# A change to a kernel

A Trainium2 kernel in raw Bass. Each change is traced through the code before it is run; then its result is given, and at the end why.

## The inputs

From the reference program:

~~~python
D_MODEL = 1024
BATCH = 1
SEQ = 256
DEPTH = 2
N_EVEN = (DEPTH + 1) // 2
N_ODD = DEPTH // 2
HEAD_DIM = 64
CONV_W = 3
A_W = D_MODEL // 2
B_W = D_MODEL - A_W
POOL_WINDOWS = (2, 4, 8, 16)
N_POOL = len(POOL_WINDOWS)
POOL_G = B_W // N_POOL
EV_IN_W = 3 * A_W + B_W
MIX_W = A_W + B_W
H_FOX = D_MODEL // (2 * HEAD_DIM)
H_MOBA = D_MODEL // (2 * HEAD_DIM)
H_ATT = H_FOX + H_MOBA
ATT_W = H_ATT * HEAD_DIM
OD_IN_W = 3 * ATT_W + H_FOX
ATTN_SCALE = HEAD_DIM ** -0.5
FOX_Q_BLOCK = 128
MOBA_BLOCK = 256
MOBA_TOPK = 3
MOBA_Q_CHUNK = 32
T5_BUCKETS = 32
T5_MAX_DIST = 128
FORGET_BIAS_INIT = 2.0
D_FF = 2816
RMS_EPS = 1e-6
GRID_W = 64
CTX_LEN = 256
N_MIXERS = 2
N_A = (DEPTH + 1) // 2
N_B = DEPTH // 2
MLA_HEADS = 8
QK_NOPE = 128
QK_ROPE = 64
V_DIM = 128
QK_DIM = QK_NOPE + QK_ROPE
Q_LORA = 384
KV_LORA = 256
ROPE_THETA = 10000.0
Q_BLOCK = 128
GM_CHUNK = 128
GM_GROUPS = 8
GM_HALF = 2 * D_MODEL
GM_GROUP_DIM = GM_HALF // GM_GROUPS
FFN_HIDDEN = 4 * D_MODEL
N_MOD = 6
def setup_inputs(seed=0):
    out = dict(first_inputs(seed))
    for name, value in second_inputs(seed + 1).items():
        if name != "x":
            out[name + "_2"] = value
    return out
def setup_inputs(seed=0):
    import zlib
    import numpy as np
    out = dict(_drawn_inputs(seed))
    spreads = {}
    factors = {'ffn_conv_b': 7.127,
     'ctx_2': 3.587,
     'norm_mix_g_2': 3.264,
     'mla_q_a_norm_2': 8.0,
     'mla_kv_a_norm_2': 8.0,
     'mla_q_norm_2': 8.0,
     'mla_k_norm_2': 8.0,
     'gm_ln_g_2': 5.544,
     'gm_ln_b_2': 24.295,
     'gm_bs_2': 5.722,
     'norm_ffn_g_2': 4.521}
    for name, (base, spread) in spreads.items():
        noise = np.random.default_rng([zlib.crc32(name.encode()), seed]).standard_normal(out[name].shape)
        drawn = base * np.exp(spread * noise) if base else spread * noise
        out[name] = jnp.asarray(drawn.astype(out[name].dtype))
    for name, factor in factors.items():
        out[name] = (out[name] * factor).astype(out[name].dtype)
    return out
~~~

## The kernel

This version passes the check below. Parts that the changes do not touch are left out, as marked.

~~~python
from contextlib import ExitStack
import concourse.bass as bass
from concourse import mybir
F32 = mybir.dt.float32
F32R = mybir.dt.float32r
ALU = mybir.AluOpType
ACT = mybir.ActivationFunctionType
AX = mybir.AxisListType
P = 128
S = 256
TT = S // P
D = 1024
KB = D // P
FF = 2816
FFB = FF // P
HID = 4096
GMH = 2048
EPS = 1e-6
SLOTS = 4
SLOT_W = 2048
HD = 64
HEADS = 16
FOX = 8
MH = 8
NOPE, ROPE, VD = 128, 64, 128
QKD = NOPE + ROPE
QL, KVL = 384, 256
# ... lines 28 to 36 left out
ROW = {}
# ... lines 38 to 43 left out
class Aff:
    def __init__(self, c, reg=None, k=0):
        self.c, self.reg, self.k = c, reg, k
    def __add__(self, n):
        return Aff(self.c + n, self.reg, self.k)
    def __sub__(self, n):
        return self + (-n)
    def __mul__(self, n):
        return Aff(self.c * n, self.reg, self.k * n)
def val(x):
    if not isinstance(x, Aff):
        return x
    return x.c if x.reg is None else x.reg * x.k + x.c
def build(nc, I, out):
    ctx = ExitStack()
    with ctx:
        def sb(name, shape, dt=F32):
            return ctx.enter_context(nc.sbuf_tensor(name, shape, dt))
        def sem(name):
            return ctx.enter_context(nc.semaphore(name))
# ... lines 64 to 70 stand in the diff
        acc = sb("acc", [P, 5, 1024])
        work = sb("work", [P, 7424])
        cst = sb("cst", [P, C_ALL])
# ... lines 74 to 79 left out
        wf = sb("wf", [P, KB, 8])
        zf = sb("zf", [P, 5, 16])
        rs = sb("rs", [P, 40])
# ... lines 83 to 89 stand in the diff
        causal = cst[:, C_MASK:C_MASK + P]
# ... lines 91 to 94 left out
        def wk(a, n):
            return work[:, a:a + n]
        hs = wk(0, 2048).rearrange("p (t d) -> p t d", t=TT)
        xf = wk(4096, 2048).rearrange("p (k t) -> p k t", k=KB)
        xn_hi3 = xn_hi[:, :].rearrange("p (k t) -> p k t", k=KB)
        xn_lo3 = xn_lo[:, :].rearrange("p (k t) -> p k t", k=KB)
# ... lines 101 to 104 left out
            return vec[:, c:c + 1]
# ... lines 106 to 111 stand in the diff
            v = kview(w)
            return lambda j: v[:, :, bass.ds(val(j * stride + c0), n)]
# ... lines 114 to 120 left out
        def add(src, kb, n, at=0):
# ... lines 122 to 130 left out
        T_POOL = len(width)
# ... lines 132 to 154 left out
        R_STEPS = HID // 256
# ... lines 156 to 172 left out
        T_QK = len(width)
# ... lines 174 to 180 left out
        T_ODO = len(width)
# ... lines 182 to 191 left out
        T_HEAD = len(width)
# ... lines 193 to 207 left out
        GM_STEPS = GMH // 256
        T_GM = add_paired(f_src(gm_w), t_src(I["gm_w_out_2"][0], 2), GM_STEPS)
        T_RELU1 = add_paired(*relu_sources(1), R_STEPS, I["ffn_w1_2"][1])
        N_TILES = len(width)
# ... lines 212 to 222 stand in the diff
        spare = width[T_HEAD]
# ... lines 224 to 226 left out
        la_qst = w_hi[s_r][:, spare + 512:spare + 768]
# ... lines 228 to 233 stand in the diff
        U_FFN1 = U_FFN0 + 16
        U_BC1 = U_FFN1 + 32
        U_RELU0 = U_BC1 + 3
        U_BC2 = U_RELU0 + 32
        U_GM = U_BC2 + 5
        U_RELU1 = U_GM + 8
        U_BC3 = U_RELU1 + 8
        stage = wk(6144, ROW_TILES * P).rearrange("p (r c) -> p r c", r=ROW_TILES)
        row_pieces, at = [], 0
        for name, n in ROWS:
            src = I[name]
            if name.endswith(("q_norm_2", "k_norm_2")):
                src = src[0:1, 0:P]
            else:
                while len(src.shape) > 1:
                    src = src.rearrange("a b -> (a b)") if len(src.shape) == 2 else src.rearrange("a b c -> (a b c)")
                src = src.rearrange("(r c) -> r c", c=P)
# ... lines 251 to 256 left out
        hi_done, lo_done, w_used = sem("hi_done"), sem("lo_done"), sem("w_used")
        side_full = [sem(f"side_full{i}") for i in range(SLOTS)]
        side_used = sem("side_used")
        in_h = [sem(f"in_h{t}") for t in range(TT)]
        part_hi, part_lo = sem("part_hi"), sem("part_lo")
        in_rows_b = sem("in_rows_b")
        first_rows = [x for x in row_pieces if x[0] == 0]
        later_rows = [x for x in row_pieces if x[0]]
        in_cst, in_rows, in_small = sem("in_cst"), sem("in_rows"), sem("in_small")
        vec_ps, vec_ready, cs_ready = sem("vec_ps"), sem("vec_ready"), sem("cs_ready")
        rb_ready, half_ready, rows_ps, rows_sb, rows_out = sem("rb_ready"), sem("half_ready"), sem("rows_ps"), sem("rows_sb"), sem("rows_out")
        bias_in, ctx_in = sem("bias_in"), sem("ctx_in")
        h_ready, sq_done, rstd_ready = sem("h_ready"), sem("sq_done"), sem("rstd_ready")
        hs_ready, xt_ps, xf_ready = sem("hs_ready"), sem("xt_ps"), sem("xf_ready")
        xn_ready = sem("xn_ready")
        fold_done, sel_ready, ada_ps, mod_ready = sem("fold_done"), sem("sel_ready"), sem("ada_ps"), sem("mod_ready")
        all_out = sem("all_out")
# ... lines 274 to 285 stand in the diff
                   "head_kv", "kqlo", "values", "a_rstd", "kn", "qpe", "kq_ps", "kq", "s_ps", "max", "exp", "p", "t_ps", "pt_a", "pt_d",
                   "o_ps", "ohi", "a_ready")
        GM = group("gm", "v", "sq", "rstd", "norm", "ws_in", "ws_ps", "ws", "bs_in", "u", "vs", "m_ps",
# ... lines 289 to 311 left out
        HEAD = {n: k for k, n in enumerate(["ev", "ffn0", "od", "ffn1", "relu0", "relu1"])}
# ... lines 313 to 329 left out
        def f_at(j, steps):
            if j < 3:
                return j
            return 2 * j - 1 if j < steps - 1 else 2 * j - 2
# ... lines 334 to 421 left out
        def _(act):
            def split(t):
                t = t if isinstance(t, Aff) else Aff(t)
                if t.c >= N_TILES:
                    return
                s, w = t.c % SLOTS, width[t.c]
                act.wait_ge(raw_full[s], val(Aff(landed[t.c], t.reg, t.k * 16 // SLOTS)))
                if t.c >= SLOTS:
                    act.wait_ge(w_used, val(t - (SLOTS - 1)))
                nc.scalar.activation(w_hi[s][:, 0:w], raw[s][:, 0:w], ACT.Copy).then_inc(hi_done, 1)
# ... lines 432 to 485 left out
            def head_copy(name, tile):
                k = HEAD[name]
                act.wait_ge(head_t, k + 1)
                nc.scalar.activation(wk(0, 512), ps[0][:, :], ACT.Copy).then_inc(head_cp, 1)
                act.wait_ge(w_used, tile + 2)
# ... lines 491 to 496 stand in the diff
                nc.scalar.activation(w_hi[t % SLOTS][:, 0:w], raw[t % SLOTS][:, 0:w], ACT.Copy).then_inc(part_hi, 1)
                nc.scalar.activation(w_hi[t % SLOTS][:, w:2 * w], raw[t % SLOTS][:, w:2 * w], ACT.Copy).then_inc(hi_done, 1)
# ... lines 499 to 588 left out
            norm("od", lambda b: col("mix_norm_g", 8 + b), late=(T_QK + 2, T_QK + 3))
# ... lines 590 to 600 stand in the diff
                if j == 3:
# ... lines 602 to 606 left out
            def at_exp(i):
                act.wait_ge(AT["max"], 2 * i + 2)
                s, c = at_sb[i % 4], 32 + 4 * (i % 4)
                src = s if i < FOX else at_bank(i)
# ... lines 611 to 760 left out
            split(T_WO + 4)
# ... lines 762 to 777 stand in the diff
                        split(f + 4)
# ... lines 779 to 791 stand in the diff
            norm("gm", lambda b: mod[:, 24 + b:25 + b], lambda b: mod[:, 16 + b:17 + b], late=(T_GMV + 2, T_GMV + 3))
            gm_v = wk(0, 4096).rearrange("p (t d) -> p t d", t=TT)
            for c in range(4):
                act.wait_ge(w_used, T_GMV + 2 * c + 2)
                for t in range(TT):
# ... lines 797 to 808 stand in the diff
                c = 512 * gm_slot(j)
                nc.scalar.activation(a_hi[:, c:c + 512], gm_t[par], ACT.Copy).then_inc(GM["ahi"], 1)
                if j < 2 or j == GM_STEPS - 1:
# ... lines 812 to 814 left out
            act.wait_ge(GM["ws"], 2)
# ... lines 816 to 848 left out
        la_kpe = acc[:, 2, 0:KT * ROPE].rearrange("p (t d) -> p t d", t=KT)
        la_rot = acc[:, 2, 256:256 + TT * ROPE].rearrange("p (t d) -> p t d", t=TT)
# ... lines 851 to 857 stand in the diff
        @block.vector
        def _(dve):
# ... lines 860 to 864 left out
            def split(t):
                t = t if isinstance(t, Aff) else Aff(t)
                if t.c >= N_TILES:
                    return
                s, w = t.c % SLOTS, width[t.c]
# ... lines 870 to 875 stand in the diff
                    c = RCOL[name] + t
                    nc.vector.tensor_scalar(hs[:, t, :], src[:, t, :], rstd[:, c:c + 1], None, ALU.mult).then_inc(hs_ready, 1)
# ... lines 878 to 917 left out
            def ada(s, slot, kb, also=None):
                s = s if isinstance(s, Aff) else Aff(s)
                tile = side[:, s.c % SLOTS, :]
                dve.wait_ge(side_full[s.c % SLOTS], val(Aff(16 * (s.c // SLOTS + 1), s.reg, s.k * 4)))
                if kb.reg is None and kb.c == 0:
                    if also is not None:
                        nc.vector.tensor_scalar(acc[:, also, :], tile, cs[:, 8:9], None, ALU.mult)
                    nc.vector.tensor_scalar(acc[:, slot, :], tile, cs[:, 0:1], None, ALU.mult).then_inc(side_used, 1)
                    return
                if also is not None:
                    nc.vector.scalar_tensor_tensor(acc[:, also, :], tile, cs[:, bass.ds(val(kb + 8), 1)], acc[:, also, :],
                                                   ALU.mult, ALU.add)
                nc.vector.scalar_tensor_tensor(acc[:, slot, :], tile, cs[:, bass.ds(val(kb), 1)], acc[:, slot, :],
                                               ALU.mult, ALU.add).then_inc(side_used, 1)
# ... lines 932 to 942 left out
            def shift_cols(dst, sums, layer, comp):
                return nc.vector.tensor_tensor(mod[:, dst:dst + 8], sums, bias_cols(layer, comp), ALU.add)
            def gain_cols(dst, sums, layer, comp, g):
                chain(shift_cols(dst, sums, layer, comp))
                return nc.vector.scalar_tensor_tensor(mod[:, dst:dst + 8], mod[:, dst:dst + 8], 1.0, g, ALU.add, ALU.mult)
# ... lines 948 to 1016 left out
                nc.vector.tensor_tensor(a_lo[:, c], ev_y, a_hi[:, c].bitcast(F32), ALU.subtract).then_inc(EV["a_ready"], 1)
# ... lines 1018 to 1045 left out
                    nc.vector.tensor_tensor(f_p, ps[bank + 1][:, :], f_s, ALU.mult).then_inc(g["prod"], 1)
# ... lines 1047 to 1049 left out
                    nc.vector.tensor_tensor(a_lo[:, c], f_p, a_hi[:, c].bitcast(F32), ALU.subtract).then_inc(g["a_ready"], 1)
# ... lines 1051 to 1100 left out
            def at_scores(i):
                dve.wait_ge(AT["s_ps"], i + 1)
                s, bank = at_sb[i % 4], at_bank(i)
                if i < FOX:
                    f = [zf[:, 4, 8 * t + i:8 * t + i + 1] for t in range(TT)]
                    nc.vector.scalar_tensor_tensor(s[:, 0:P], bank[:, 0:P], f[0], causal, ALU.add, ALU.add).then_inc(AT["s_sb"], 1)
                    nc.vector.tensor_scalar(s[:, P:2 * P], bank[:, P:2 * P], f[1], None, ALU.add).then_inc(AT["s_sb"], 1)
# ... lines 1108 to 1115 left out
            boundary("od", late=(T_QK + 2, T_QK + 3))
# ... lines 1117 to 1122 stand in the diff
                nc.vector.tensor_tensor(zf[:, 0, 8 * t:8 * t + 8], ps[7][:, 8 * t:8 * t + 8], bf[:, :], ALU.add).then_inc(AT["z"], 1)
            dve.wait_ge(AT["z"], 2)
            chain(nc.vector.tensor_scalar(zf[:, 2, :], zf[:, 0, :], 0.0, None, ALU.min))
# ... lines 1126 to 1143 stand in the diff
            dve.wait_ge(rows_out, 16)
            for i in range(4):
                at_scores(i)
            dve.wait_ge(ada_ps, 1)
# ... lines 1148 to 1152 left out
            gain_cols(24, sums[:, 8:16], 0, 1, g_mix).then_inc(mod_ready, 1)
# ... lines 1154 to 1329 left out
            boundary("relu0", acc[:, 0, :], bank0=0, late=(T_RELU0 + 2, T_RELU0 + 3))
            g_mix1 = vec[:, ROW["norm_mix_g_2"] + 8:ROW["norm_mix_g_2"] + 16]
# ... lines 1332 to 1357 stand in the diff
                    step(Aff(j), j % 2, Aff(base + j), 2 if j == 2 else 0, Aff(0) if j == 2 else None)
# ... lines 1359 to 1363 left out
                for j in range(3 if n else 9, R_STEPS):
                    step(Aff(j), j % 2, Aff(base + f_at(j, R_STEPS)), 0 if j == 14 else 1, Aff(j - 2) if j <= 9 else None)
                    if n == 0 and 9 < j < 13:
                        fold((0, 1, 3)[j - 10], wk(0, 1024), wk(1024 + 32 * (j - 10), 32), 3 if j == 12 else None)
# ... lines 1368 to 1375 stand in the diff
                for t in range(TT):
                    dve.wait_ge(GM["v"], 2 * c + t + 1)
                    at = 40 + 24 * t + 6 * c
                    nc.vector.bn_stats(st[:, at:at + 6], gm_v[:, t, 512 * c:512 * c + 512]).then_inc(GM["sq"], 1)
# ... lines 1380 to 1382 left out
            dve.wait_ge(GM["ws_ps"], 1)
            for c in range(2):
                nc.vector.tensor_copy(gm_wst[:, 512 * c:512 * c + 512], ps[6 + c][:, :]).then_inc(GM["ws"], 1)
# ... lines 1386 to 1395 left out
            def gm_norm(q):
                vv = [gm_v[:, t, 512 * q:512 * q + 512] for t in range(TT)]
                units = [U_BC2 + 1 + 2 * (q // 2) + m for m in range(2)]
# ... lines 1399 to 1403 left out
                if q % 2:
                    last.then_inc(side_used, 1)
                    dve.wait_ge(side_used, units[0] + 1)
# ... lines 1407 to 1410 left out
                if q % 2:
                    last.then_inc(side_used, 1)
                    dve.wait_ge(side_used, units[1] + 1)
# ... lines 1414 to 1416 left out
            def gm_slice(j):
# ... lines 1418 to 1423 stand in the diff
                    .then_inc(GM["t"], 1)
                if j + 1 < GM_STEPS:
                    gm_slice(j + 1)
                if 2 <= j < GM_STEPS - 1:
# ... lines 1428 to 1434 stand in the diff
                if j == GM_STEPS - 1:
                    fold(0, acc[:, 1, :], wk(6656, 32), 4)
                if j < 2 or j == GM_STEPS - 1:
                    split(f + 4)
                if 3 <= j < 6:
                    for kb in range(3 * j - 9, min(3 * j - 6, KB)):
                        if kb:
                            dve.wait_ge(side_used, U_GM + kb)
# ... lines 1443 to 1453 stand in the diff
            gm_step(2)
# ... lines 1455 to 1459 left out
            def relu1_mods():
                dve.wait_ge(ada_ps, 7)
                gain_cols(40, ps[3][:, 0:8], 1, 4, g_ffn1).then_inc(mod_ready, 1)
# ... lines 1463 to 1468 left out
        def _(pe):
            def parts(s, c, n):
                return w_hi[s][:, c:c + n], w_lo[s][:, c:c + n]
            def f_tile(t, bank, fresh=None, mid=None):
                t = t if isinstance(t, Aff) else Aff(t)
                pe.wait_ge(lo_done, val(t + 1))
                for b in range(2):
                    o = ps[bank][:, b * S:b * S + S]
                    if b and mid is not None:
                        mid()
                    for k in range(KB):
                        if fresh is not None and b == 0 and k % 2 == 0:
                            pe.wait_ge(xn_ready, XN[fresh] + k // 2 + 1)
                        hi, lo = parts(t.c % SLOTS, k * 256 + b * P, P)
# ... lines 1483 to 1488 stand in the diff
                pe.wait_ge(lo_done, val(t + 1))
                cuts = [(c, min(512, n - c)) for c in range(0, n, 512)]
                for m, k in enumerate(blocks):
                    for tt in range(TT):
                        xh, xl = (y[:, k, tt * P:tt * P + P] for y in x)
                        begin, end = first and m == 0, last and m == len(blocks) - 1
# ... lines 1495 to 1504 left out
            def t_half(tiles, tt, bank, n, x, fresh=None, mid=None, free=True):
                for i, (t, blocks) in enumerate(tiles):
                    if tt == 0:
                        pe.wait_ge(lo_done, t + 1)
                    for m, k in enumerate(blocks):
                        if mid is not None and mid[0] == (i, m):
                            mid[1]()
                        if fresh is not None and k % 2 == 0:
                            pe.wait_ge(xn_ready, XN[fresh] + 4 * tt + k // 2 + 1)
                        xh, xl = (y[:, k, tt * P:tt * P + P] for y in x)
                        hi, lo = parts(t % SLOTS, m * n, n)
                        o = ps[bank][:, 0:n]
                        nc.tensor.matmul(o, xh, hi, start=i == 0 and m == 0, stop=False)
                        nc.tensor.matmul(o, xh, lo, start=False, stop=False)
                        last = nc.tensor.matmul(o, xl, hi, start=False, stop=i == len(tiles) - 1 and m == len(blocks) - 1)
                    if tt == 1 and free:
                        last.then_inc(w_used, 1)
                return last
# ... lines 1523 to 1555 left out
            def transposes(name, t):
                for c in range(2):
                    pe.wait_ge(hs_ready, HS[name] + 2 * t + c + 1)
                    for m in range(4):
                        b = 4 * c + m
                        last = nc.tensor.transpose(ps[bank_of(name, t, c)][:, m * P:m * P + P], hs[:, t, b * P:b * P + P], ident)
                    last.then_inc(xt_ps, 1)
# ... lines 1563 to 1596 left out
            def head_out(name):
                for tt in range(TT):
                    pe.wait_ge(head_cp, 2 * HEAD[name] + tt + 1)
                    for i in range(2):
                        for b in range(2):
                            c = 512 * tt + 256 * i + P * b
                            last = nc.tensor.transpose(ps[2 + i][:, b * S + tt * P:b * S + tt * P + P], wk(c, P), ident)
                last.then_inc(head_ps, 1)
            def fold_out(red, bank, c0=0):
                parts4 = red.rearrange("p (b m) -> p m b", m=4)
                n = parts4.shape[2]
                for m in range(4):
                    last = nc.tensor.matmul(ps[bank][32 * m:32 * m + 32, c0:c0 + n], sel, parts4[:, m, :], start=True, stop=True)
                return last
# ... lines 1611 to 1660 left out
            def gated(n, base, after):
# ... lines 1662 to 1690 left out
                pe.wait_ge(g["a_ready"], G_STEPS - 2)
                t_tile(base + 4 * G_STEPS - 6, (0, 1), False, False)
                if n == 1:
                    pe.wait_ge(g["prod"], G_STEPS)
                    norm("ctx")
                def ready(i):
                    pe.wait_ge(g["a_ready"], G_STEPS - 1 + i)
                t_tail([(base + 4 * G_STEPS - 5, (2, 3)), (base + 4 * G_STEPS - 4, (4, 5))], False, ready, after)
# ... lines 1699 to 1709 stand in the diff
                            last = nc.tensor.matmul(ps[7][:, 8 * t:8 * t + 8], xf[:, k, t * P:t * P + P], wf[:, k, :],
                                                    start=k == 0, stop=k == KB - 1)
# ... lines 1712 to 1721 left out
            def at_scores(i):
# ... lines 1723 to 1735 left out
                qk = [(at_bank(n), at_qk[HD * (n % 2):HD * (n % 2) + HD, n // 2, :], at_qk[HD * (n % 2):HD * (n % 2) + HD, 8 + n // 2, :])
# ... lines 1737 to 1758 left out
            def out_piece(tile, tt, blocks, begin=False, free=False):
                for m, k in blocks:
                    xh, xl = (y[:, k, tt * P:tt * P + P] for y in (a_hi3, a_lo3))
                    for x_part, w_part in ((xh, 0), (xh, 1), (xl, 0)):
                        for c in range(2):
                            w = parts(tile % SLOTS, m * D + 512 * c, 512)[w_part]
                            last = nc.tensor.matmul(ps[2 * tt + c][:, :], x_part, w,
# ... lines 1766 to 1776 stand in the diff
                if j == 1:
                    pe.wait_ge(sel_ready, 1)
                    pe.wait_ge(fold_done, 1)
                    pe.wait_ge(AT["s_sb"], 12)
                    fold_out(od_red, 3, 384).then_inc(ada_ps, 1)
            for i in range(0, HEADS, 2):
# ... lines 1783 to 1786 left out
                if i + 4 < HEADS:
# ... lines 1788 to 1796 stand in the diff
                at_sums(i)
            pe.wait_ge(lo_done, T_ODO + 2)
            out_piece(T_ODO + 1, 0, ((0, 2), (1, 3)))
            out_piece(T_ODO + 1, 1, ((0, 2), (1, 3)), free=True)
            def od_ready(i):
# ... lines 1802 to 1808 stand in the diff
                pe.wait_ge(LA["kscaled"], KT)
                for b in range(2):
                    for t in range(KT):
# ... lines 1812 to 1826 stand in the diff
            cqt = [y[:, 1024:1792].rearrange("p (k t) -> p k t", k=3) for y in (xn_hi, xn_lo)]
            def la_project(i, x, nk, tiles, base, n, where, fresh=None):
                for m in tiles:
                    for k in range(nk):
                        if fresh is not None and m == 0:
                            pe.wait_ge(LA["l_ready"], fresh + k)
                        hi, lo = parts((T_HEAD + i) % SLOTS, base + k * n, n)
# ... lines 1834 to 1938 left out
            def la_ready(i):
# ... lines 1940 to 1950 stand in the diff
                        w = base + 3
                    elif j.reg is None and j.c == R_STEPS - 3:
                        w = base + 2 * R_STEPS - 3
                    else:
                        w = j * 2 + (base + 2)
# ... lines 1956 to 1962 stand in the diff
# ... lines 1963 to 1966 left out
# ... lines 1967 to 1980 stand in the diff
            relu(0, T_RELU0, "gm")
            for c in range(4):
                if c == 2:
# ... lines 1984 to 1990 stand in the diff
                    for g in range(8):
                        last = nc.tensor.transpose(ps[6 + g // 4][:, (g % 4) * P:(g % 4) * P + P], gm_ws[:, g * P:g * P + P], ident)
# ... lines 1993 to 2000 stand in the diff
                    pe.wait_ge(GM["t"], j - 1)
# ... lines 2002 to 2006 left out
                last.then_inc(GM["m_ps"], 1)
            def gm_t_step(j):
                pe.wait_ge(GM["a_ready"], j + 1)
# ... lines 2010 to 2019 stand in the diff
            for j in range(3, 7):
                gm_u(j)
# ... lines 2022 to 2027 left out
            def gm_ready(i):
                pe.wait_ge(GM["a_ready"], GM_STEPS - 1 + i)
            def gm_columns():
                pe.wait_ge(fold_done, 4)
# ... lines 2032 to 2221 left out
~~~

## The check

Each version is built for the chip and then run in the instruction-level simulator with its race detector on. The run must end, and the outputs must be finite and agree with the reference within bounds. A version can fail by a data race, a semaphore race, a deadlock, NaN or inf, wrong values, a read of memory that it has not written, or a refusal by the build. The simulator fills memory that was never written with NaN and refuses most reads of bytes that still belong to an earlier tile.

## Change 1, to the kernel above

~~~diff
--- before.py
+++ after.py
@@ -64,7 +64,9 @@
         raw = [sb(f"raw{i}", [P, SLOT_W]) for i in range(SLOTS)]
         w_hi = [sb(f"w_hi{i}", [P, SLOT_W], F32R) for i in range(SLOTS)]
         w_lo = [sb(f"w_lo{i}", [P, SLOT_W], F32R) for i in range(SLOTS)]
-        xn_hi, xn_lo = sb("xn_hi", [P, KB * S], F32R), sb("xn_lo", [P, KB * S], F32R)
+        xn = sb("xn", [P, 2 * KB * S], F32R)
+        xn_hi, xn_lo = xn[:, 0:KB * S], xn[:, KB * S:]
+        xn_both = xn[:, :].rearrange("p (c k t) -> p k c t", c=2, k=KB)
         a_hi, a_lo = sb("a_hi", [P, KB * S], F32R), sb("a_lo", [P, KB * S], F32R)
         h = sb("h", [P, TT, D])
         side = sb("side", [P, SLOTS, 1024])
@@ -83,7 +85,8 @@
         rstd = sb("rstd", [P, 40])
         half = sb("half", [P, 8])
         rel = sb("rel", [33, 8])
-        ps = [ctx.enter_context(nc.psum_tensor(f"ps{i}", [P, 512], F32)) for i in range(8)]
+        banks = ctx.enter_context(nc.psum_tensor("ps", [P, 8 * 512], F32))
+        ps = [banks[:, 512 * i:512 * i + 512] for i in range(8)]
         ident = cst[:, C_ID:C_ID + P]
         tri_ones = cst[:, C_U:C_U + 2 * P]
         ones = cst[:, C_U + P:C_U + 2 * P]
@@ -106,6 +109,11 @@
         def vcol(name, n):
             return vec[:, bass.ds(val(n + ROW[name]), 1)]
         scratch = nc.dram_tensor("bias_rows", (8, 512), F32, kind="Internal").ap()
+        def wide(bank):
+            v = banks[:, 512 * bank:512 * bank + 1024].rearrange("p (b c t) -> p b c t", b=2, c=2)
+            return v[:, :, 0, :], v[:, :, 1, :]
+        def pair(x):
+            return x.rearrange("p (b t) -> p b t", b=2)
         def kview(w):
             return w.rearrange("(k p) n -> p k n", p=P)
         def f_src(w, c0=0, stride=256, n=256):
@@ -212,11 +220,11 @@
         at_sb = [wk(6144, 384), wk(6528, 384), acc[:, 4, 0:384], acc[:, 4, 384:768]]
         at_pt = [wk(6912, 384), acc[:, 3, 640:1024]]
         def at_bank(i):
-            return ps[(i + 2) % 4]
+            return ps[i % 4]
         def at_out_bank(i):
             return ps[4 + i // 2 % 2]
         def at_pt_bank(i):
-            return ps[i if i < 2 else 6 + i % 2]
+            return ps[2 + i if i < 2 else 6 + i % 2]
         gate_row = a_hi[:, 1024:1408]
         pick = a_lo[:, 1024:2048].rearrange("p (h q) -> p h q", h=FOX)
         s_k, s_r = (T_HEAD + 3) % SLOTS, (T_HEAD + 2) % SLOTS
@@ -228,6 +236,10 @@
         la_red = wk(3072, 64)
         od_red = wk(6912, 128)
         GM_BANK = [0, 2, 6, 4]
+        GM_WIDE = 6
+        J_QK, J_RELU0 = 0, 6
+        J_GM = J_RELU0 + R_STEPS - 2
+        J_RELU1 = J_GM + GM_WIDE
         LOOP0, LOOP1 = 2, 8
         TRIPS = (LOOP1 - LOOP0) // 2
         U_FFN0 = 0
@@ -274,12 +286,13 @@
         q_done = sem("q_done")
         head_t, head_cp, head_ps = sem("head_t"), sem("head_cp"), sem("head_ps")
         dve_step, pool_step = sem("dve_step"), sem("pool_step")
+        low_out, join_done = sem("low_out"), sem("join_done")
         def group(prefix, *names):
             return {n: sem(f"{prefix}_{n}") for n in names}
         EV = group("ev", "gate", "prod", "tap2", "tap1", "conv", "y", "yhi", "a_ready", "pin", "pool", "phi",
                    "pool_ready", "pool_a", "ybf", "ybhi")
         FFN = [group(f"ffn{n}", "a0", "tap", "conv", "silu", "prod", "ahi", "a_ready") for n in range(2)]
-        RELU = [group(f"relu{n}", "relu", "sq", "ahi", "a_ready") for n in range(2)]
+        RELU = [group(f"relu{n}", "sq", "ahi", "a_ready") for n in range(2)]
         AT = group("at", "qk", "v_sb", "v_act", "z_ps", "z", "nabs", "ez", "ln", "neg", "f_ps", "f", "sel", "s_ps", "s_sb",
                    "max", "exp", "p", "t_ps", "pt", "o_ps", "ohi", "a_ready")
         LA = group("la", "kv_sb", "q_sb", "ksq", "qsq", "psq", "krstd", "qrstd", "kscaled", "qscaled", "lt_ps", "lxf", "l_ready", "a_ps", "a_sq",
@@ -491,6 +504,8 @@
                 nc.scalar.activation(wk(512, 512), ps[1][:, :], ACT.Copy).then_inc(head_cp, 1)
             def ev_gain(b):
                 return col("mix_norm_g", b)
+            def low_copy(dst, bank):
+                nc.scalar.activation(pair(dst), wide(bank)[1], ACT.Copy).then_inc(low_out, 1)
             def split_parts(t):
                 act.wait_ge(raw_full[t % SLOTS], landed[t])
                 w = width[t] // 2
@@ -590,11 +605,15 @@
             head_copy("od", T_QK)
             act.wait_ge(head_ps, HEAD["od"] + 1)
             for j in range(8):
-                if j >= 2:
+                if j < 2:
+                    nc.scalar.activation(wk(512 * j, 512), ps[2 + j][:, :], ACT.Copy, scale=HD ** -0.5).then_inc(AT["qk"], 1)
+                else:
                     act.wait_ge(w_used, T_QK + j + 1)
-                nc.scalar.activation(wk(512 * j, 512), ps[(j - 2) % 4][:, :], ACT.Copy, scale=HD ** -0.5 if j < 4 else 1.0)\
-                    .then_inc(AT["qk"], 1)
+                    low_copy(wk(512 * j, 512), 2 * (j % 2))
                 split(T_QK + j + 4)
+                if 2 <= j < 4:
+                    act.wait_ge(join_done, J_QK + j - 1)
+                    nc.scalar.activation(wk(512 * j, 512), wk(512 * j, 512), ACT.Copy, scale=HD ** -0.5).then_inc(AT["qk"], 1)
                 if j == 2:
                     act.wait_ge(sel_ready, 1)
                     nc.scalar.activation(pick, sel[:, 0:FOX].unsqueeze(2).to_broadcast([P, FOX, P]), ACT.Copy).then_inc(AT["sel"], 1)
@@ -762,16 +781,21 @@
             split(T_WO + 5)
             r_r, r_s = wk(6144, 512), [wk(2048 + 512 * m, 512) for m in range(2)]
             def relu(n, base):
-                g = RELU[n]
-                def step(j, par, f, bank, more):
+                g, joins = RELU[n], J_RELU1 if n else J_RELU0
+                def step(j, par, f, more):
                     if j.c < 2:
                         act.wait_ge(head_ps, HEAD[f"relu{n}"] + 1)
+                        src = ps[2 + j.c][:, :]
                     else:
                         act.wait_ge(w_used, val(f + 1))
-                    nc.scalar.activation(r_r, ps[bank][:, :], ACT.Relu).then_inc(g["relu"], 1)
-                    if j.c >= 2:
+                        low_copy(r_r, 2 * par)
                         split(f + 4)
-                    act.wait_ge(g["sq"], val(j + 1))
+                        act.wait_ge(join_done, val(j + (joins - 1)))
+                        src = r_r
+                    nc.scalar.activation(r_r, src, ACT.Relu).then_inc(g["sq"], 1)
+                    act.wait_ge(g["sq"], val(j * 2 + 1))
+                    nc.scalar.activation(r_s[par], r_r, ACT.Square).then_inc(g["sq"], 1)
+                    act.wait_ge(g["sq"], val(j * 2 + 2))
                     c = 512 * a_slot(j, par)
                     nc.scalar.activation(a_hi[:, c:c + 512], r_s[par], ACT.Copy).then_inc(g["ahi"], 1)
                     if j.c < 2:
@@ -779,13 +803,13 @@
                     for m in range(more):
                         split(f + 5 + m)
                 for j in range(3):
-                    step(Aff(j), j % 2, Aff(base + j), (2, 3, 0)[j], 2 if j == 2 else 0)
+                    step(Aff(j), j % 2, Aff(base + j), 2 if j == 2 else 0)
                 with act.Fori(0, 5) as i:
                     for m in range(2):
                         j = Aff(3 + m, i, 2)
-                        step(j, 1 - m, j * 2 + (base - 1), 1 - m, 1)
+                        step(j, 1 - m, j * 2 + (base - 1), 1)
                 for j in range(13, R_STEPS):
-                    step(Aff(j), j % 2, Aff(base + f_at(j, R_STEPS)), j % 2, (1, 0, 1)[j - 13])
+                    step(Aff(j), j % 2, Aff(base + f_at(j, R_STEPS)), (1, 0, 1)[j - 13])
             norm("relu0", lambda b: mod[:, 40 + b:41 + b], lambda b: mod[:, 32 + b:33 + b], late=(T_RELU0 + 2, T_RELU0 + 3))
             head_copy("relu0", T_RELU0)
             relu(0, T_RELU0)
@@ -797,12 +821,17 @@
                     nc.scalar.activation(gm_v[:, t, 512 * c:512 * c + 512], ps[GM_BANK[c] + t][:, :], ACT.Gelu).then_inc(GM["v"], 1)
                 split(T_GMV + 2 * c + 4)
                 split(T_GMV + 2 * c + 5)
-            gm_u = wk(6144, 512)
+            gm_u = [wk(6144 + 512 * m, 512) for m in range(2)]
             gm_t = [acc[:, 4, 512 * m:512 * m + 512] for m in range(2)]
             def gm_step(j):
                 f, par = T_GM + f_at(j, GM_STEPS), j % 2
-                act.wait_ge(w_used, f + 1)
-                nc.scalar.activation(gm_u, ps[par][:, :], ACT.Gelu).then_inc(GM["u"], 1)
+                if j < GM_WIDE:
+                    act.wait_ge(w_used, f + 1)
+                    low_copy(gm_u[par], 6 if j == 1 else 0)
+                    act.wait_ge(join_done, J_GM + j + 1)
+                else:
+                    act.wait_ge(w_used, f + 1)
+                nc.scalar.activation(gm_u[par], gm_u[par] if j < GM_WIDE else ps[par][:, :], ACT.Gelu).then_inc(GM["u"], 1)
                 if 2 <= j < GM_STEPS - 1:
                     split(f + 4)
                 act.wait_ge(GM["prod"], j + 1)
@@ -851,7 +880,7 @@
         r_r, r_s = wk(6144, 512), [wk(2048 + 512 * m, 512) for m in range(2)]
         gm_v = wk(0, 4096).rearrange("p (t d) -> p t d", t=TT)
         gm_bs, gm_wst, gm_ws = wk(4096, 1024), wk(5120, 1024), wk(6144, 1024)
-        gm_u = wk(6144, 512)
+        gm_u = [wk(6144 + 512 * m, 512) for m in range(2)]
         gm_t = [acc[:, 4, 512 * m:512 * m + 512] for m in range(2)]
         gm_vs = acc[:, 3, 0:512].rearrange("p (t c) -> p t c", t=TT)
         SEG = [(0, P), (P, 3 * P)]
@@ -870,6 +899,9 @@
                 dve.wait_ge(hi_done, val(t + 1))
                 nc.vector.tensor_tensor(w_lo[s][:, 0:w], raw[s][:, 0:w], w_hi[s][:, 0:w].bitcast(F32), ALU.subtract)\
                     .then_inc(lo_done, 1)
+            def join(x, bank, count):
+                dve.wait_ge(low_out, val(count))
+                nc.vector.tensor_tensor(pair(x), wide(bank)[0], pair(x), ALU.add).then_inc(join_done, 1)
             def scale(name, src):
                 for t in range(TT):
                     dve.wait_ge(rstd_ready, 2 * RSTD[name] + t + 1)
@@ -1117,6 +1149,9 @@
             nc.vector.tensor_reduce(sel, ident.rearrange("p (g r) -> p r g", g=4), AX.X, ALU.add).then_inc(sel_ready, 1)
             split(T_QK + 4)
             split(T_QK + 5)
+            def at_join(j):
+                join(wk(512 * j, 512), 2 * (j % 2), J_QK + j - 1)
+            at_join(2)
             dve.wait_ge(in_small, 16 * 5)
             dve.wait_ge(AT["z_ps"], 1)
             for t in range(TT):
@@ -1126,18 +1161,23 @@
             nc.vector.scalar_tensor_tensor(zf[:, 1, :], zf[:, 2, :], 2.0, zf[:, 0, :], ALU.mult, ALU.subtract).then_inc(AT["nabs"], 1)
             fold(0, wk(4096, 1024), od_red[:, 0:32])
             split(T_QK + 6)
+            at_join(3)
             fold(1, wk(4096, 1024), od_red[:, 32:64])
             split(T_QK + 7)
+            at_join(4)
             dve.wait_ge(AT["ln"], 1)
             nc.vector.tensor_tensor(zf[:, 3, :], zf[:, 1, :], zf[:, 2, :], ALU.subtract).then_inc(AT["neg"], 1)
             chain(nc.vector.memset(gate_row.bitcast(F32), 0.0))
+            at_join(5)
             dve.wait_ge(AT["f_ps"], 1)
             nc.vector.tensor_scalar(zf[:, 4, :], ps[6][:, 0:16], -1.0, None, ALU.mult)
             at_gate_rows()
             split(T_QK + 8)
             fold(2, wk(4096, 1024), od_red[:, 64:96])
+            at_join(6)
             split(T_QK + 9)
             fold(3, wk(4096, 1024), od_red[:, 96:128], 1)
+            at_join(7)
             for j in range(6, 8):
                 split(T_QK + j + 4)
             dve.wait_ge(AT["f"], 1)
@@ -1332,26 +1372,27 @@
             g_ffn1 = vec[:, ROW["norm_ffn_g_2"] + 8:ROW["norm_ffn_g_2"] + 16]
             def relu0_mods():
                 dve.wait_ge(ada_ps, 6)
-                shift_cols(16, ps[3][:, 0:8], 1, 0)
-                shift_cols(32, ps[3][:, 16:24], 1, 3)
-                gain_cols(24, ps[3][:, 8:16], 1, 1, g_mix1).then_inc(mod_ready, 1)
+                shift_cols(16, ps[0][:, 0:8], 1, 0)
+                shift_cols(32, ps[0][:, 16:24], 1, 3)
+                gain_cols(24, ps[0][:, 8:16], 1, 1, g_mix1).then_inc(mod_ready, 1)
             def relu(n, base):
-                g = RELU[n]
+                g, joins = RELU[n], J_RELU1 if n else J_RELU0
                 def step(j, par, f, more, kb=None):
-                    dve.wait_ge(g["relu"], val(j + 1))
-                    nc.vector.tensor_tensor(r_s[par], r_r, r_r, ALU.mult).then_inc(g["sq"], 1)
                     if j.c >= 2:
-                        split(f + 4)
+                        join(r_r, 2 * par, j + (joins - 1))
+                    units = []
+                    if kb is not None:
+                        units = [(kb * 4 + (U_RELU0 + c), c) for c in range(4)] if n == 0 else [(kb + U_RELU1, 1)]
+                    if n == 1 and kb is not None and kb.c:
+                        dve.wait_ge(side_used, val(kb + U_RELU1))
+                    for unit, slot in units[:2]:
+                        ada(unit, slot, kb)
                     dve.wait_ge(g["ahi"], val(j + 1))
                     c = slice(a_slot(j, par) * 512, a_slot(j, par) * 512 + 512)
                     nc.vector.tensor_tensor(a_lo[:, c], r_s[par], a_hi[:, c].bitcast(F32), ALU.subtract).then_inc(g["a_ready"], 1)
-                    if j.c < 2:
-                        split(f + 4)
-                    if kb is not None and n == 0:
-                        for c in range(4):
-                            ada(kb * 4 + (U_RELU0 + c), c, kb)
-                    if kb is not None and n == 1:
-                        ada(kb + U_RELU1, 1, kb)
+                    split(f + 4)
+                    for unit, slot in units[2:]:
+                        ada(unit, slot, kb)
                     for m in range(more):
                         split(f + 5 + m)
                 for j in range(3):
@@ -1368,8 +1409,8 @@
                     if j == 13:
                         dve.wait_ge(ada_ps, 8 if n else 5)
                         gate_rows(1 if n else 2, (2, 3), U_BC3 if n else U_BC2)
-                    if n == 0 and j == 14:
-                        relu0_mods()
+                if n == 0:
+                    relu0_mods()
             relu(0, T_RELU0)
             boundary("gm", acc[:, 4, :], late=(T_GMV + 2, T_GMV + 3))
             def gm_stats(c):
@@ -1418,6 +1459,8 @@
                 return nc.vector.tensor_copy(gm_vs, gm_v[:, :, j * 256:j * 256 + 256]).then_inc(GM["vs"], 1)
             def gm_step(j):
                 f, par = T_GM + f_at(j, GM_STEPS), j % 2
+                if 2 <= j < GM_WIDE:
+                    gm_join(j)
                 dve.wait_ge(GM["m_ps"], j + 1)
                 nc.vector.tensor_tensor(gm_t[par].rearrange("p (b q) -> p b q", b=4), ps[2 + par][:, :].rearrange("p (b q) -> p b q", b=4),
                                         gm_bs[:, j * P:j * P + P].unsqueeze(1).to_broadcast([P, 4, P]), ALU.add)\
@@ -1428,7 +1471,7 @@
                     split(f + 4)
                 dve.wait_ge(GM["t"], j + 1)
                 dve.wait_ge(GM["u"], j + 1)
-                nc.vector.tensor_tensor(gm_t[par], gm_t[par], gm_u, ALU.mult).then_inc(GM["prod"], 1)
+                nc.vector.tensor_tensor(gm_t[par], gm_t[par], gm_u[par], ALU.mult).then_inc(GM["prod"], 1)
                 dve.wait_ge(GM["ahi"], j + 1)
                 c = slice(512 * gm_slot(j), 512 * gm_slot(j) + 512)
                 nc.vector.tensor_tensor(a_lo[:, c], gm_t[par], a_hi[:, c].bitcast(F32), ALU.subtract).then_inc(GM["a_ready"], 1)
@@ -1443,11 +1486,15 @@
                         ada(U_GM + kb, 0, Aff(kb))
                 for m in range(gm_more(j)):
                     split(f + 5 + m)
+            def gm_join(j):
+                join(gm_u[j % 2], 6 if j == 1 else 0, J_GM + j + 1)
             gm_slice(0)
             split(T_GM + 2)
+            gm_join(0)
             split(T_GM + 3)
             dve.wait_ge(GM["bs_in"], 16)
             gm_step(0)
+            gm_join(1)
             gm_norm(1)
             gm_step(1)
             gm_norm(2)
@@ -1483,6 +1530,18 @@
                         nc.tensor.matmul(o, hi, xn_hi3[:, k, :], start=k == 0, stop=False)
                         nc.tensor.matmul(o, hi, xn_lo3[:, k, :], start=False, stop=False)
                         last = nc.tensor.matmul(o, lo, xn_hi3[:, k, :], start=False, stop=k == KB - 1)
+                last.then_inc(w_used, 1)
+            def f_wide(t, bank, mid=None):
+                t = t if isinstance(t, Aff) else Aff(t)
+                pe.wait_ge(lo_done, val(t + 1))
+                for b in range(2):
+                    o = ps[bank + b]
+                    if b and mid is not None:
+                        mid()
+                    for k in range(KB):
+                        hi, lo = parts(t.c % SLOTS, k * 256 + b * P, P)
+                        nc.tensor.matmul(o[:, :].rearrange("p (c t) -> p c t", c=2), hi, xn_both[:, k], start=k == 0, stop=False)
+                        last = nc.tensor.matmul(o[:, 0:S], lo, xn_hi3[:, k, :], start=False, stop=k == KB - 1)
                 last.then_inc(w_used, 1)
             def t_tile(t, blocks, first, last, x=(a_hi3, a_lo3), free=True, bank0=4, n=D, done=None):
                 t = t if isinstance(t, Aff) else Aff(t)
@@ -1699,11 +1758,13 @@
             gated(0, T_FFN0, "od")
             head("od", T_QK)
             for j in range(2, 8):
-                if j < 4:
-                    pe.wait_ge(head_cp, 2 * HEAD["od"] + j - 1)
+                if j == 2:
+                    pe.wait_ge(head_cp, 2 * HEAD["od"] + 1)
+                elif j == 3:
+                    pe.wait_ge(AT["qk"], 2)
                 else:
-                    pe.wait_ge(AT["qk"], j - 3)
-                f_tile(T_QK + j, (j - 2) % 4, mid=(lambda: head_out("od")) if j == 2 else None)
+                    pe.wait_ge(join_done, J_QK + j - 3)
+                f_wide(T_QK + j, 2 * (j % 2), mid=(lambda: head_out("od")) if j == 2 else None)
                 if j == 2:
                     for t in range(TT):
                         for k in range(KB):
@@ -1766,11 +1827,12 @@
                                                     start=begin and m == 0 and x_part is xh and w_part == 0, stop=False)
                 if free:
                     last.then_inc(w_used, 1)
-            pe.wait_ge(AT["qk"], 6)
+            pe.wait_ge(AT["qk"], 4)
+            pe.wait_ge(join_done, J_QK + 5)
             pe.wait_ge(AT["f"], 1)
             pe.wait_ge(AT["sel"], 1)
             at_scores(0)
-            pe.wait_ge(AT["qk"], 8)
+            pe.wait_ge(join_done, J_QK + 6)
             at_scores(2)
             for j in range(4):
                 t_tile(T_V + j, (2 * j, 2 * j + 1), j == 0, j == 3, x=(xn_hi3, xn_lo3))
@@ -1788,9 +1850,9 @@
                     at_scores(i + 4)
                 elif i == 12:
                     pe.wait_ge(lo_done, T_ODO + 1)
-                    out_piece(T_ODO, 1, ((0, 0), (1, 1)), begin=True)
+                    out_piece(T_ODO, 0, ((0, 0), (1, 1)), begin=True)
                 else:
-                    out_piece(T_ODO, 0, ((0, 0), (1, 1)), begin=True, free=True)
+                    out_piece(T_ODO, 1, ((0, 0), (1, 1)), begin=True, free=True)
                 if i == 0:
                     pe.wait_ge(AT["v_sb"], 2)
                     pe.wait_ge(AT["v_act"], 2)
@@ -1802,7 +1864,7 @@
                 pe.wait_ge(AT["a_ready"], HEADS // 2)
             t_tail([(T_ODO + 2, (4, 5)), (T_ODO + 3, (6, 7))], False, od_ready, "ffn1", bank0=0)
             gated(1, T_FFN1, None)
-            xn = (xn_hi3, xn_lo3)
+            xn_parts = (xn_hi3, xn_lo3)
             kv_tiles = [(T_LA, range(4)), (T_LA + 1, range(4, 8))]
             q_tiles = [(T_LA + 2, range(4)), (T_LA + 3, range(4, 8))]
             def latent_kv():
@@ -1812,15 +1874,15 @@
                         last = nc.tensor.transpose(ps[4 + b][:, t * P:t * P + P], kva[:, t, b * P:b * P + P], ident)
                 last.then_inc(LA["lt_ps"], 1)
             pe.wait_ge(xn_ready, XN["ctx"] + 4)
-            t_half(kv_tiles, 0, 0, KVL + ROPE, xn, mid=((1, 2), lambda: transposes("lat", 0))).then_inc(LA["a_ps"], 1)
-            t_half(kv_tiles, 1, 1, KVL + ROPE, xn, free=False).then_inc(LA["a_ps"], 1)
+            t_half(kv_tiles, 0, 0, KVL + ROPE, xn_parts, mid=((1, 2), lambda: transposes("lat", 0))).then_inc(LA["a_ps"], 1)
+            t_half(kv_tiles, 1, 1, KVL + ROPE, xn_parts, free=False).then_inc(LA["a_ps"], 1)
             pe.wait_ge(fold_done, 2)
             fold_out(la_red, 3).then_inc(ada_ps, 1)
-            t_half(kv_tiles, 0, 7, KVL + ROPE, xn, "lat", ((1, 1), lambda: transposes("lat", 1))).then_inc(LA["a_ps"], 1)
+            t_half(kv_tiles, 0, 7, KVL + ROPE, xn_parts, "lat", ((1, 1), lambda: transposes("lat", 1))).then_inc(LA["a_ps"], 1)
             pe.wait_ge(LA["kv_sb"], 2)
-            t_half(q_tiles, 0, 1, QL, xn).then_inc(LA["a_ps"], 1)
-            t_half(kv_tiles, 1, 0, KVL + ROPE, xn, "lat")
-            t_half(q_tiles, 1, 2, QL, xn, mid=((1, 2), latent_kv))
+            t_half(q_tiles, 0, 1, QL, xn_parts).then_inc(LA["a_ps"], 1)
+            t_half(kv_tiles, 1, 0, KVL + ROPE, xn_parts, "lat")
+            t_half(q_tiles, 1, 2, QL, xn_parts, mid=((1, 2), latent_kv))
             pe.wait_ge(LA["lxf"], 2)
             rows(0, (4, 5)).then_inc(ada_ps, 1)
             ckv = [y[:, 0:1024].rearrange("p (k t) -> p k t", k=2) for y in (xn_hi, xn_lo)]
@@ -1940,11 +2002,11 @@
                 pe.wait_ge(LA["a_ready"], MH - 1 + i)
             t_tail([(T_WO + 2, (4, 5)), (T_WO + 3, (6, 7))], False, la_ready, "relu0", bank0=0)
             def relu(n, base, after):
-                g = RELU[n]
+                g, joins = RELU[n], J_RELU1 if n else J_RELU0
                 name = f"relu{n}"
                 def f_step(j, par):
-                    pe.wait_ge(g["relu"], val(j - 1))
-                    f_tile(j * 2 + (base - 1) if j.reg is not None else base + f_at(j.c, R_STEPS), par)
+                    pe.wait_ge(g["sq"], val(j * 2 - 3))
+                    f_wide(j * 2 + (base - 1) if j.reg is not None else base + f_at(j.c, R_STEPS), 2 * par)
                 def t_step(j, slot, first=False):
                     pe.wait_ge(g["a_ready"], val(j + 1))
                     if j.reg is None and j.c == 0:
@@ -1956,7 +2018,7 @@
                     t_tile(w, (2 * slot, 2 * slot + 1), first, False)
                 head(name, base)
                 pe.wait_ge(head_cp, 2 * HEAD[name] + 1)
-                f_tile(base + 2, 0, mid=lambda: head_out(name))
+                f_wide(base + 2, 0, mid=lambda: head_out(name))
                 t_step(Aff(0), 2, first=True)
                 t_step(Aff(1), 1)
                 with pe.Fori(0, 5) as i:
@@ -1967,14 +2029,16 @@
                 f_step(Aff(13), 1)
                 t_step(Aff(12), 0)
                 pe.wait_ge(side_used, U_BC3 if n else U_BC2)
+                pe.wait_ge(join_done, joins + 12)
                 rows(1 if n else 2, (2, 3)).then_inc(ada_ps, 1)
                 f_step(Aff(14), 0)
-                if n == 0:
-                    pe.wait_ge(side_used, U_BC2 + 1)
-                    pe.wait_ge(fold_done, 3)
-                    fold_out(wk(1024, 96), 3).then_inc(ada_ps, 1)
+                pe.wait_ge(side_used, (U_BC3 if n else U_BC2) + 1)
                 f_step(Aff(15), 1)
                 t_step(Aff(13), 1)
+                if n == 0:
+                    pe.wait_ge(fold_done, 3)
+                    pe.wait_ge(join_done, joins + 13)
+                    fold_out(wk(1024, 96), 0).then_inc(ada_ps, 1)
                 def ready(i):
                     pe.wait_ge(g["a_ready"], R_STEPS - 1 + i)
                 t_tail([(base + 2 * R_STEPS - 2, (0, 1)), (base + 2 * R_STEPS - 1, (4, 5))], False, ready, after)
@@ -1984,7 +2048,7 @@
                     pe.wait_ge(GM["ws"], 2)
                 tiles = [(T_GMV + 2 * c + m, range(4 * m, 4 * m + 4)) for m in range(2)]
                 for tt in range(TT):
-                    t_half(tiles, tt, GM_BANK[c] + tt, 512, xn, "gm" if c == 0 else None,
+                    t_half(tiles, tt, GM_BANK[c] + tt, 512, xn_parts, "gm" if c == 0 else None,
                            ((1, 2), lambda: transposes("gm", 1)) if c == 0 and tt == 0 else None)
                 if c == 0:
                     pe.wait_ge(GM["ws_in"], 16)
@@ -1993,8 +2057,11 @@
                     last.then_inc(GM["ws_ps"], 1)
             def gm_u(j):
                 if j >= 2:
-                    pe.wait_ge(GM["u"], j - 1)
-                f_tile(T_GM + f_at(j, GM_STEPS), j % 2)
+                    pe.wait_ge(join_done, J_GM + (1 if j == 2 else min(j, GM_WIDE)))
+                if j < GM_WIDE:
+                    f_wide(T_GM + f_at(j, GM_STEPS), 6 if j == 1 else 0)
+                else:
+                    f_tile(T_GM + f_at(j, GM_STEPS), j % 2)
             def gm_mix(j):
                 pe.wait_ge(GM["vs"], j + 1)
                 if j >= 2:
@@ -2010,10 +2077,12 @@
                 t_tile(T_GM + t_at(j, GM_STEPS), (2 * gm_slot(j), 2 * gm_slot(j) + 1), j == 0, False)
             pe.wait_ge(GM["v"], 4)
             gm_u(0)
+            pe.wait_ge(GM["v"], 6)
             gm_u(1)
             gm_mix(0)
             gm_u(2)
             gm_mix(1)
+            pe.wait_ge(join_done, J_GM + 2)
             gm_t_step(0)
             gm_mix(2)
             gm_t_step(1)
~~~

### Trace

1. The diff, hunk by hunk.
- `xn` replaces the two `xn_hi`/`xn_lo` buffers; `xn_both` orders it `p k c t`.
- One PSUM tensor `banks`, sliced into `ps[0..7]`; `wide` and `pair` views.
- `at_bank` becomes `i % 4`; `at_pt_bank` uses banks 2 and 3 for i < 2.
- `GM_WIDE`, `J_*` bases; semaphores `low_out`, `join_done`; RELU loses `relu`.
- ACT: `low_copy`; QK loop, `relu` and `gm_step` rewritten; `gm_u` doubled.
- DVE: `join`, `at_join`, `gm_join`; relu `step` reordered; `relu0_mods` reads `ps[0]` after the loop.
- PE: `f_wide`; waits changed in QK, scores, `relu`, `gm_u`; `out_piece` order swapped; `xn` becomes `xn_parts`.

2. Memory and shapes. `xn` is 2·2048 fp32 elements, the sum of the old two. `xn_both[:, k]` is [128, 2, 256], steps 2048 and 1, so 512 moving columns. The output is one 2 KiB bank, which the Trainium skill's PSUM page gives as the limit. Dim 0 stays the partition. `banks` is 4096 fp32, all 16 KiB, and each `ps[i]` starts on a bank.

3. Arithmetic of `f_wide`. The first matmul has `start=k == 0` over all 512 columns; `lo` adds to columns 0:256 only. Bank b holds hi·xhi + lo·xhi on the left and hi·xlo on the right. Does `wide` pair them? `(b c t)` with b=2, c=2 gives t=256; `[1]` is the right halves, `[0]` the left. `join` sums both. The same three products as before. The right half never receives `stop=True`. The PSUM page (the Trainium skill) states that `last_mm` has no observable effect and that a synchronised read of a partial sum is allowed; what the simulator makes of the flag is not printed.

4. ACT/DVE bank conflict. `low_copy` reads both banks, then increments `low_out`; `join` waits on it before reading. `low_copy` itself waits on `w_used` f+1, attached to the last matmul. No overlap.

5. QK counts. j=2: `low_out` 1, `at_join(2)` waits J_QK+1=1, ACT waits `join_done` 1. j=7: both 6. PE j=2 writes bank 0 after `head_cp` +1 (first head copy). Could bank 1 be written while ACT copies it? `mid` calls `head_out`, which waits for the second copy, before b=1. j=3 uses banks 2, 3, holding the head transposes: `AT["qk"]` 2 covers both reads. j=4 waits `join_done` 1 for banks 0, 1; j=7 waits 4, which is join 5 on banks 2, 3. Closed.

6. QK progress. DVE `at_join(2)` needs ACT j=2, which needs tile T_QK+2, split in the boundary. ACT's `split(T_QK+6)` needs `w_used` T_QK+3, just reached. DVE emits `nabs` before `at_join(3)`. `at_join(4)` stands before the wait on `ln` and before `neg`, so a PE wait on `neg` before tile 4 would close a cycle. The PE lines with `f_ps` are left out; no printed line shows such a cycle.

7. Scores. `AT["qk"]` now reaches 4: j=0..3, the scaled q tiles. PE waits 4 and `join_done` 5, which is join 6 on banks 0, 1, and includes k tile 4. `at_scores(2)` waits 6, join 7, banks 2, 3. Heads 0–3 and the first two `at_pt_bank` values are the old layout with pairs exchanged: both heads 2, 3 and pt 0, 1 moved together. `out_piece` moved too: i=12 writes banks 0, 1, the home of heads 12, 13; i=14 writes 2, 3.

8. `fold_out(od_red, 3, 384)` did not move. Does bank 3 now clash? It waits `AT["s_sb"]` 12. Two increments per forget head are printed; further increments lie in lines left out, though 12 fits three for each of four heads. The later transpose of head 1 lands in bank 3, while DVE reads the sums there. Formerly `at_scores(4)` wrote banks 2, 3 at about that point on PE. The wait that holds that transpose is in left-out lines. No printed fault.

9. Relu on ACT. joins=6. j=2: `low_out` 7, `join_done` 7; j=15: 20. `sq` runs 2j+1 (Relu), 2j+2 (Square), all from ACT. PE j=3 waits 3: Relu 1 has left `ps[3]`. j=14 waits 25, Relu 12, which waited for join 12. r_s[par] at j overwrites what DVE read at j−2: join j comes after that subtraction in DVE order, and ACT waits for it. Step 0 and 1 use fresh halves. `r_r` is rewritten by `low_copy` only after Square's own wait.

10. The loop: j = 3+m+2i, so `j * 2 - 3` starts at 3 and moves 4 a trip, two increments per step. Tile 5 has slot 1 if the base is a multiple of 4, and moves 4 tiles a trip. Last trip i=4: j=11, 12; count for 12 is 21, Relu 10. Good.

11. DVE relu order. `join`, up to two `ada`, subtraction, `split(f + 4)`, remaining `ada`. For n=0 the unit order 0,1,2,3 is kept. For n=1, kb>0 waits `side_used` kb+U_RELU1, reached by the previous `ada`; kb=0 skips it. ACT splits f+4 before its join wait, so DVE is not starved. No cycle.

12. End of relu. Rows into banks 2, 3 wait `join_done` joins+12: join 13, the user of those banks. Tile 14 uses 0, 1. Tile 15 uses 2, 3 and waits `side_used` U+1. Is that the end of `gate_rows`? Its body is left out; the old `fold_out` into bank 3 relied on the same count for n=0. DVE reaches `gate_rows` after step 13, needing nothing of tile 15. `fold_out` into bank 0 waits joins+13, join 14. `relu0_mods` then reads bank 0 before `boundary("gm")`, which makes the `hs_ready` increments PE's transposes need. `ada_ps` order remains 5, 6.

13. GM. J_GM = 6+14 = 20, J_RELU1 = 26; six joins, matching. `gm_u(0)` banks 0, 1 after `v` 4; `gm_u(1)` banks 6, 7 after `v` 6 (c=2 uses 6, 7). `gm_t_step(0)` writes 4..7 and waits `join_done` 22, join 1. `gm_u(2)` waits 21; j=3 waits 23; j=5 waits 25; j=6 and 7 wait 26, join 5. Mix banks 2, 3 are apart. DVE joins 0 before `gm_step(0)`, 1 after it; ACT step 1 needs join 1 and has already supplied what step 0 needs. Join 2 needs ACT step 1 finished, which `prod` 2 from DVE step 1 allows. No cycle.

14. `gm_u[1]` is work 6656..7168, over `gm_ws` and `wk(6656, 32)`. ACT writes it after `act.wait_ge(GM["ws"], 2)`, by when the transposes have read `gm_ws`. The fold at j=7 comes after `prod` 7 and the subtraction on DVE. `low_copy` at j follows ACT's wait for `prod` j−1, so the old half is consumed.

15. Weighing. The riskiest new accesses are tile 15 in banks 2, 3, closed by `(U_BC3 if n else U_BC2) + 1`, and the wide tile 1 of GM in 6, 7, closed by `J_GM + 2`. Left-out lines (`f_ps` placement, any further wait on `AT["qk"]`) and the missing stop flag leave some risk. The forecast is a pass.

Verdict before the run: it passes the check (chance of passing: 77 in 100).

### Result

The version passed the check. It also gave the right result on a Trainium2 chip.

## Why change 1 passed

A near version failed with a data race:

~~~text
RaceCondition: Single-core race (core 0)
WRITE(work) without proper synchronization with prior op READ(work) which is PE instruction #1882, but this WRITE is only synchronized with PE instructions through #1877.
Prior Instruction I-5987 :  PE Matmult out=[dt.float32@ps_set+3584:[[4096, 128], [1, 8]]] in=[dt.float32@wf_set+32:[[64, 128], [1, 8]], dt.float32@work_set+5120:[[7424, 128], [1, 128]]] start_tensor_calc=False stop_tensor_calc=False tile_size=(128, 128) tile_position=(0, 0) 
[cut]
~~~

From that version to this one (the hunks that bear on the fault; 4 others are left out):

~~~diff
--- before.py
+++ after.py
@@ -241,5 +241,4 @@
         J_GM = J_RELU0 + R_STEPS - 2
         J_RELU1 = J_GM + GM_WIDE
-        at_low, relu_low, gm_low = wk(5120, 512), wk(6656, 512), acc[:, 3, 512:1024]
         LOOP0, LOOP1 = 2, 8
         TRIPS = (LOOP1 - LOOP0) // 2
@@ -611,7 +610,5 @@
                 else:
                     act.wait_ge(w_used, T_QK + j + 1)
-                    if j > 2:
-                        act.wait_ge(join_done, J_QK + j - 2)
-                    low_copy(at_low, 2 * (j % 2))
+                    low_copy(wk(512 * j, 512), 2 * (j % 2))
                 split(T_QK + j + 4)
                 if 2 <= j < 4:
@@ -903,7 +900,7 @@
                 nc.vector.tensor_tensor(w_lo[s][:, 0:w], raw[s][:, 0:w], w_hi[s][:, 0:w].bitcast(F32), ALU.subtract)\
                     .then_inc(lo_done, 1)
-            def join(dst, bank, low, count):
+            def join(x, bank, count):
                 dve.wait_ge(low_out, val(count))
-                nc.vector.tensor_tensor(pair(dst), wide(bank)[0], pair(low), ALU.add).then_inc(join_done, 1)
+                nc.vector.tensor_tensor(pair(x), wide(bank)[0], pair(x), ALU.add).then_inc(join_done, 1)
             def scale(name, src):
                 for t in range(TT):
@@ -1154,5 +1151,5 @@
             split(T_QK + 5)
             def at_join(j):
-                join(wk(512 * j, 512), 2 * (j % 2), at_low, J_QK + j - 1)
+                join(wk(512 * j, 512), 2 * (j % 2), J_QK + j - 1)
             at_join(2)
             dve.wait_ge(in_small, 16 * 5)
~~~

The `od` phase was most exposed. PE multiplies `xf` by `wf` into `ps[7]` right after tile 2, while ACT copies that tile's low half out. `xf = wk(4096, 2048)` occupies work 4096 to 6143. ACT waits only `act.wait_ge(w_used, T_QK + j + 1)`, an increment attached to the tile's last matmul, ahead of the `xf` matmuls. Nothing orders the copy after them, so its destination must miss `xf`. `low_copy(wk(512 * j, 512), 2 * (j % 2))` with j from 2 to 7 covers 1024 to 4095, ending exactly where `xf` starts.

The near version copied to `at_low`, `wk(5120, 512)`, which is `xf` blocks 4 and 5. The message names that read: `work_set+5120` with `wf_set+32` (k = 4, t = 0) into `ps_set+3584` (bank 7). PE #1877 is likely tile 2's last matmul; #1882 is then the fifth `xf` matmul, k = 4. The writing instruction is cut from the message; it is likely the j = 2 `low_copy`.

The deciding rule, from the code and the message, is that a wait covers only instructions up to the one carrying the increment. The join in place reads and writes the same elements after `low_out`, and ACT rescales only after `join_done`.

The trace in hindsight. The forecast was right. Steps 5, 9, 12 and 13 carried it: their bank and semaphore counts recompute. The trace missed the risk the near version exposes: step 5 counted banks and waits but never set the `low_copy` ranges in `work` against `xf`, and step 15 ranked two PSUM accesses as riskiest.

Steps 6 and 8 rested on left-out lines, as did step 12 for the end of `gate_rows`. Step 10's "slot 1" assumes `T_RELU0` is a multiple of `SLOTS`, which it is not; the slot is 0. The simulator pass settles the missing stop flag of step 3 and the `f_ps` cycle doubt of step 6 for this build; the chip gave the right result too.

To carry over. When a PSUM evacuation gets a new SBUF destination, compute its range against every operand that PE still reads after the matmul whose increment the copy waits on. A wait for that matmul does not cover the matmuls issued behind it.
